# A change to a kernel

A Trainium2 kernel in raw Bass. Each change is traced through the code before it is run; then its result is given, and at the end why.

## The inputs

From the reference program:

~~~python
D_MODEL = 1024
BATCH = 1
SEQ = 512
DEPTH = 1
GRID_W = 64
CTX_LEN = 256
NA_HEADS = 8
NA_HEAD_DIM = 64
NA_WIDTH = NA_HEADS * NA_HEAD_DIM
NA_KH = 8
NA_KW = 16
NA_QB_W = 16
NA_KB_W = NA_QB_W + NA_KW
NA_NCB = GRID_W // NA_QB_W
HG_HEADS = 4
HG_DK = 128
HG_WIDTH = HG_HEADS * HG_DK
HG_CHUNK = 64
MIX_WIDTH = NA_WIDTH + HG_WIDTH
IN_COLS = 3 * NA_WIDTH + 5 * HG_WIDTH
PEER_HEADS = 8
PEER_NKEYS = 128
PEER_EXPERTS = PEER_NKEYS * PEER_NKEYS
PEER_TOPK = 16
PEER_DQ = 256
PEER_BLOCK = 128
N_MOD = 6
EPS = 1e-6
SB_HEADS = 8
SB_HEAD_DIM = 64
SB_WIDTH = SB_HEADS * SB_HEAD_DIM
MLA_HEADS = 8
MLA_NOPE_DIM = 64
MLA_ROPE_DIM = 32
MLA_V_DIM = 64
MLA_Q_RANK = 384
MLA_KV_RANK = 256
MLA_WIDTH = MLA_HEADS * MLA_V_DIM
MLA_QK_DIM = MLA_NOPE_DIM + MLA_ROPE_DIM
Q_BLOCK = 128
ROPE_BASE = 10000.0
SPLITS = (SB_WIDTH, SB_WIDTH, SB_WIDTH, SB_WIDTH,
          MLA_Q_RANK, MLA_KV_RANK, MLA_ROPE_DIM, MLA_WIDTH,
          D_MODEL, D_MODEL)
IN_WIDTH = int(sum(SPLITS))
def setup_inputs(seed=0):
    out = dict(first_inputs(seed))
    for name, value in second_inputs(seed + 1).items():
        if name != "x":
            out[name + "_2"] = value
    return out
def setup_inputs(seed=0):
    import zlib
    import numpy as np
    out = dict(_drawn_inputs(seed))
    spreads = {}
    factors = {'ctx': 2.833,
     'b_mod': 5.407,
     'norm1': 5.118,
     'norm2': 3.796,
     'na_rpb': 8.0,
     'hg_lb': 5.201,
     'hg_norm': 6.613,
     'b_ada_2': 8.0,
     'norm_gain_2': 8.0,
     'q_norm_gain_2': 8.0,
     'w_uq_2': 6.682,
     'kv_norm_gain_2': 8.0,
     'w_ukv_2': 3.224,
     'w_branch_b_2': 3.332,
     'final_norm_gain_2': 2.773}
    for name, (base, spread) in spreads.items():
        noise = np.random.default_rng([zlib.crc32(name.encode()), seed]).standard_normal(out[name].shape)
        drawn = base * np.exp(spread * noise) if base else spread * noise
        out[name] = jnp.asarray(drawn.astype(out[name].dtype))
    for name, factor in factors.items():
        out[name] = (out[name] * factor).astype(out[name].dtype)
    return out
~~~

## The kernel

This version passes the check below. Parts that the changes do not touch are left out, as marked.

~~~python
from contextlib import ExitStack
import numpy as np
import concourse.bass as bass
from concourse import mybir
F32 = mybir.dt.float32
F32R = mybir.dt.float32r
U32 = mybir.dt.uint32
I32 = mybir.dt.int32
ALU = mybir.AluOpType
ACT = mybir.ActivationFunctionType
AX = mybir.AxisListType
P = 128
D = 1024
T = 512
C = 256
KT = D // P
# ... lines 17 to 19 left out
HG = 4
EPS = 1e-6
NEG = -1e30
LOWEST = -3e38
NKEYS, TOPK, PH = 128, 16, 8
CHUNK = 512
SLOTS = 2
# ... lines 27 to 38 left out
def col(k, name, a=0, b=None):
    start, count = COL[name]
    return k.cols[:, start + a:start + (count if b is None else b)]
class Kernel:
    def __init__(self, nc, dram, out):
        self.nc, self.dram, self.out = nc, dram, out
# ... lines 45 to 47 left out
        self.chunk, self.mm, self.kind, self.dest, self.N, self.out = chunk, mm, kind, dest, N, out
        self.act, self.dve, self.after_act, self.after_dve, self.before = act, dve, after_act, after_dve, before
def chain(eng, sem, start=0):
    state = [start]
    def link(ins):
        state[0] += 1
        ins.then_inc(sem, 1)
        eng.wait_ge(sem, state[0])
        return state[0]
    link.state = state
# ... lines 58 to 87 left out
    k.at = {name: i for i, (name, _) in enumerate(s)}
    k.used = {}
    k.issued = 0
def chunk_view(k, name):
    i = k.at[name]
    _, kt, n = k.stream[i][1].shape
    return k.ring[:, i % SLOTS, 0:kt * n].rearrange("p (k n) -> p k n", k=kt)
def chunk_landed(k, eng, name):
    i = k.at[name]
    eng.wait_ge(k.ring_full[i % SLOTS], 16 * (i // SLOTS + 1))
def load_chunks(k, eng, last):
    while k.issued <= min(last, len(k.stream) - 1):
        i = k.issued
        if i >= SLOTS:
            sem, value = k.used[i - SLOTS]
# ... lines 103 to 108 stand in the diff
        def sb(name, shape, dt=F32):
            return ctx.enter_context(nc.sbuf_tensor(name, shape, dt))
        ctxT = sb("ctxT", [P, KT, C])
        hcT = sb("hcT", [P, KT, C])
        vnat = sb("vnat", [P, 4, 512])
# ... lines 114 to 120 stand in the diff
        lbt = sb("lbt", [P, 4, 8])
# ... lines 122 to 124 left out
        squared = k.sem("squared")
# ... lines 126 to 132 stand in the diff
        lbs, lb_exp = k.sem("lb_in"), k.sem("lb_exp")
# ... lines 134 to 136 left out
        def feature_job(chunk, n, tokens, kind, dest):
            w = chunk_view(k, chunk)
            src, N = (hT, T) if tokens == "x" else (hcT, C)
# ... lines 140 to 173 left out
        n_mod = 0
        mods = [f"mod{i}" for i in range(4)] + [f"mod{i}" for i in range(4, 12)] + [f"ada{i}" for i in range(6)]
# ... lines 176 to 178 left out
        block = ctx.enter_context(nc.Block())
        @block.sync
        def _(sp):
            sp.dma_start(k.cols[:], k.dram["cols"]).then_inc(load_cols, 16)
            xv = k.dram["xT"].rearrange("(k p) t -> p k t", p=P)
            for h in range(2):
                sp.dma_start(k.xT[:, 4 * h:4 * h + 4, :], xv[:, 4 * h:4 * h + 4, :]).then_inc(load_x[h], 16)
            sp.dma_start(ctxT[:], k.dram["ctxT"].rearrange("(k p) t -> p k t", p=P)).then_inc(load_c, 16)
            load_chunks(k, sp, k.at["in2"] + 1)
            sp.wait_ge(evac, v_last)
            for c in range(NCB):
                k0 = min(max(QB * c - KB // 4, 0), GW - KB)
# ... lines 191 to 197 stand in the diff
            pool.memset(k.ones[:], 1.0).then_inc(ones_ready, 1)
            pool.memset(k.zeros[:], 0.0).then_inc(consts, 1)
            pool.wait_ge(consts, 1)
            pool.affine_select(out=k.ident[:], in_=k.zeros[:, 0:P], compare_op=ALU.not_equal, fill=1.0, base=0,
                               pattern=[[-1, P]], channel_multiplier=1).then_inc(consts, 1)
        @block.vector
        def _(dve):
# ... lines 205 to 241 left out
            for j, job in enumerate(jobs):
                if job.kind == "silu":
                    n += 1
                    dve.wait_ge(evac, j + 1)
                    dve.tensor_tensor(job.dest, ps[:, j % NB, 0:job.N], sig[:, n % 2, :], ALU.mult).then_inc(gated, 1)
                if j == f_last - 1:
                    dve.wait_ge(evac, f_last)
                    for d in range(2):
                        for h in range(HG):
                            i = 4 * d + h
# ... lines 252 to 261 stand in the diff
            act.activation(sgc[:, 0:16], k.cols[:, 0:16], ACT.Sigmoid).then_inc(sg_c, 1)
            act.wait_ge(lbs, 2)
            act.activation(lbt[:, 0:2, :], lbt[:, 0:2, :], ACT.Exp).then_inc(lb_exp, 1)
# ... lines 265 to 290 left out
        def _(pe):
# ... lines 292 to 298 left out
            for t in range(KT):
# ... lines 300 to 316 stand in the diff
                if job.chunk != now:
                    now = job.chunk
                    chunk_landed(k, pe, now)
                if j >= NB:
                    pe.wait_ge(evac, j - NB + 1)
                    if jobs[j - NB].kind == "silu":
                        pe.wait_ge(gated, silu_before[j - NB])
# ... lines 324 to 331 stand in the diff
    items = [(2 * hp + s, c) for hp in range(4) for c in range(NCB) for s in range(2)]
    N = len(items)
    variant = [0, 1, 1, 2]
    with ExitStack() as ctx:
        def sb(name, shape, dt=F32):
            return ctx.enter_context(nc.sbuf_tensor(name, shape, dt))
# ... lines 338 to 340 left out
        s_sb = sb("s_sb", [P, 3, 512])
# ... lines 342 to 346 left out
        exped, recip, normed = k.sem("na_exp"), k.sem("na_recip"), k.sem("na_normed")
        turned, turned_sb, summed, stored = (k.sem("na_turned"), k.sem("na_turned_sb"), k.sem("na_pv"),
                                             k.sem("na_stored"))
        block = ctx.enter_context(nc.Block())
        @block.sync
        def _(sp):
            for r in range(ROWS):
# ... lines 354 to 359 stand in the diff
            for v, off in enumerate((16, 8, 0)):
                pool.tensor_tensor(bias[:, v].rearrange("p a h m -> p (a h) m"),
                                   toep[:, :, :, off:off + KB].rearrange("p a h m -> p (a h) m"),
                                   mask[:, v, :].unsqueeze(1).to_broadcast([P, ROWS * NH, KB]),
                                   ALU.add).then_inc(table, 1)
        @block.tensor
        def _(pe):
            def scores(i):
# ... lines 368 to 377 left out
            def turn(i):
                pe.wait_ge(normed, i + 1)
                if i >= 2:
                    pe.wait_ge(turned_sb, i - 1)
                for j in range(4):
                    last = pe.transpose(ps[:, 2 + i % 2, j * P:(j + 1) * P], s_sb[:, i % 3, j * P:(j + 1) * P],
                                        k.ident[:])
                last.then_inc(turned, 1)
            def values(i):
# ... lines 387 to 389 left out
                if i % 2 == 0 and pair >= 2:
                    pe.wait_ge(stored, pair - 1)
                a = DH * (h % 2)
                for j in range(4):
                    v = (k.vw[:, 2 * c + j, :] if j < 2 else k.vc[:, j - 2, :])[:, h * DH:(h + 1) * DH]
# ... lines 395 to 400 stand in the diff
                if 0 <= n - 2 < N:
# ... lines 402 to 407 stand in the diff
            for n in range(N + 1):
                if n < N:
                    h, c = items[n]
                    dve.wait_ge(scored, n + 1)
                    if n >= 3:
                        dve.wait_ge(turned, n - 2)
# ... lines 414 to 420 left out
                    dve.tensor_reduce(mx[:, n, 2:3], mx[:, n, 0:2], AX.X, ALU.max, negate=True).then_inc(nmax, 1)
                if n >= 1:
                    i = n - 1
                    dve.wait_ge(exped, i + 1)
                    dve.reciprocal(sums[:, i, 1:2], sums[:, i, 0:1]).then_inc(recip, 1)
# ... lines 426 to 431 stand in the diff
                if n < N:
                    act.wait_ge(nmax, n + 1)
                    act.activation(s_sb[:, n % 3, :], s_sb[:, n % 3, :], ACT.Exp, bias=mx[:, n, 2:3],
                                   accum_out=sums[:, n, 0:1]).then_inc(exped, 1)
                if 0 <= n - 2 < N:
                    i = n - 2
                    act.wait_ge(turned, i + 1)
# ... lines 439 to 448 left out
def phase_hgrn(k):
    nc, ps = k.nc, k.ps
    TILES = T // P
    LEV = 7
    with ExitStack() as ctx:
        def sb(name, shape, dt=F32):
            return ctx.enter_context(nc.sbuf_tensor(name, shape, dt))
        kk = sb("kk", [P, HG, T])
        suf = sb("suf", [P, HG, T])
        qd = sb("qd", [P, 2, HG, T])
        kd = sb("kd", [P, 2, HG, T])
        A = sb("A_diag", [P, HG * TILES, P])
# ... lines 461 to 471 left out
        kk_ready, ready, updated = k.sem("kk_ready"), k.sem("level_ready"), k.sem("level_updated")
# ... lines 473 to 476 left out
        def n_ready(d, s):
            return 19 * d + min(2 * s, 19)
        def n_mm(d, s, half=1):
            return 18 * d + (2 * s + half + 1 if s <= LEV else s + 9)
        def n_upd(d, s):
            return 17 * d + min(2 * s, 17)
        def halves(x, s, d):
            v = x.rearrange("p h t -> p (h t)").rearrange("p (n two m) -> p n two m", two=2, m=1 << (s - 1))
            return v[:, :, d, :], v[:, :, 1 - d, :]
        def totals(pre, s, d):
            m = 1 << (s - 1)
            a, b = halves(pre, s, d)
            at = 0 if d else m - 1
            return [x[:, :, at:at + 1].to_broadcast([P, HG * T // (2 * m), m]) for x in (a, b)]
        block = ctx.enter_context(nc.Block())
        @block.sync
        def _(sp):
            sp.dma_start(pred_f, k.dram["pred"].rearrange("p d s t -> p (d s t)")).then_inc(preds, 16)
        @block.gpsimd
        def _(pool):
            for d in range(2):
# ... lines 498 to 503 left out
                for s in range(1, 11):
# ... lines 505 to 520 left out
                    pre = k.fx[d]
# ... lines 522 to 533 left out
        def _(dve):
# ... lines 535 to 552 left out
            for d in range(2):
                if d:
# ... lines 555 to 560 stand in the diff
                            src = ps[:, 2 * half:2 * half + 2, :].rearrange("p b (i t) -> p (b i) t", t=P)
                            dst = A[:, 8 * half:8 * half + 8, :]
# ... lines 563 to 572 left out
                    else:
# ... lines 574 to 577 left out
# ... lines 578 to 594 stand in the diff
# ... lines 595 to 700 left out
class Norm:
# ... lines 702 to 704 left out
        (self.squared, self.summed, self.mean, self.rooted, self.inverse, self.scaled, self.done) = k.norm_sems
# ... lines 706 to 728 left out
    def act_affine(self, act):
        for t in range(self.tiles):
            act.wait_ge(self.scaled, self.t0 + t + 1)
            extra = {} if self.shift is None else {"bias": self.shift[:, t:t + 1]}
            act.activation(self.dst[:, t, :], self.dst[:, t, :], ACT.Copy if self.shift is None else ACT.Identity,
                           scale=self.gain[:, t:t + 1], **extra).then_inc(self.done, 1)
    def wait(self, eng, tiles=None):
        eng.wait_ge(self.done, self.t0 + (self.tiles if tiles is None else tiles))
def phase_route(k):
# ... lines 738 to 761 stand in the diff
        cdve = k.sem("c_dve_chain")
        out_mm, out_sb, a2_ready = k.sem("out_mm"), k.sem("out_sb"), k.sem("c_gain_ready")
        q_mm, q_sb, keys_in = k.sem("peer_q_mm"), k.sem("peer_q_sb"), k.sem("peer_keys_loaded")
        s_mm, s_ready, s_used = k.sem("peer_s_mm"), k.sem("peer_s_ready"), k.sem("peer_s_used")
# ... lines 766 to 777 stand in the diff
            load_chunks(k, sp, k.at["wq3"])
        @block.gpsimd
        def _(pool):
            pool.iota(io16[:], pattern=[[1, TOPK]], base=0, channel_multiplier=0).then_inc(io_ready, 1)
# ... lines 782 to 795 stand in the diff
            link = chain(dve, cdve)
            dve.scalar_tensor_tensor(a2[:], k.mod[:, 32:40], 1.0, col(k, "norm2"), ALU.add, ALU.mult)\
               .then_inc(a2_ready, 1)
            for n in range(KT):
                dve.wait_ge(out_mm, n + 1)
                dve.scalar_tensor_tensor(k.xT[:, n, :], ps[:, n % 4, :], k.mod[:, 16 + n:17 + n], k.xT[:, n, :],
                                         ALU.mult, ALU.add).then_inc(out_sb, 1)
# ... lines 803 to 868 stand in the diff
            norm.act_square(act)
# ... lines 870 to 890 stand in the diff
                if n % 4 == 0:
                    chunk_landed(k, pe, f"out{n // 4}")
# ... lines 893 to 898 left out
# ... lines 899 to 905 stand in the diff
                    pe.wait_ge(q_sb, n - 3)
                w = chunk_view(k, f"wq{n // 4}")
                for t in range(KT):
# ... lines 909 to 938 stand in the diff
            return ctx.enter_context(nc.sbuf_tensor(name, shape, dt))
# ... lines 940 to 946 stand in the diff
        NI = TB // G
        def turns(eng, body):
            with eng.Fori(0, T // (2 * TB)) as o:
                for half in range(2):
                    with eng.Fori(0, NI) as i:
                        body(o, half, i, o * (2 * NI) + i + half * NI)
# ... lines 953 to 975 stand in the diff
                    if j % 4 == 3:
                        last.then_inc(mixed, 1)
            turns(pe, body)
        @block.scalar
        def _(act):
            def body(o, half, i, n):
                for b in range(4):
                    act.wait_ge(mixed, n * 4 + (b + 5))
                    if b == 0:
                        act.wait_ge(wrote[half], 16 * (o + 1))
                    act.activation(gs[half][:].rearrange("p a t -> p t a")[:, bass.ds(i * G + 4 * b, 4), :],
                                   ps[:, b, :].rearrange("p (t a) -> p t a", a=NKEYS), ACT.Copy).then_inc(evac, 1)
# ... lines 988 to 1009 left out
def phase_experts(k):
    nc, ps = k.nc, k.ps
    GE = EXPERT_TILES
    NG = NKEYS // GE
    with ExitStack() as ctx:
        def sb(name, shape, dt=F32):
            return ctx.enter_context(nc.sbuf_tensor(name, shape, dt))
# ... lines 1017 to 1038 left out
        block = ctx.enter_context(nc.Block())
# ... lines 1040 to 1210 left out
    def add(self, chunk, mm, out, act=None, dve=None, after_act=False, after_dve=0, before=None):
# ... lines 1212 to 1215 left out
        return sum(x.act is not None for x in self.list[:n]), sum(x.dve is not None for x in self.list[:n])
    def run_pe(self, pe, first=0, last=None):
# ... lines 1218 to 1235 left out
    def run_act(self, act, first=0, last=None):
# ... lines 1237 to 1242 left out
    def run_dve(self, dve, first=0, last=None):
# ... lines 1244 to 1255 left out
    nc, ps = k.nc, k.ps
    hT = k.mixT
    with ExitStack() as ctx:
        def sb(name, shape, dt=F32):
            return ctx.enter_context(nc.sbuf_tensor(name, shape, dt))
# ... lines 1261 to 1269 left out
        pos_i, turns = rope_x[:, 0, :].bitcast(I32), rope_s[:, 0, :]
# ... lines 1271 to 1336 left out
        block = ctx.enter_context(nc.Block())
# ... lines 1338 to 1355 left out
        def _(sp):
            R = slice(NOPE, QKD)
            sp.dma_start(pos_i[R], k.dram["positions"].to_broadcast([ROPE, T])).then_inc(rope_in, 16)
            sp.dma_start(k.rope_cols[R], k.dram["rope_cols"]).then_inc(rope_in, 16)
            load_chunks(k, sp, k.at["ukv"] + SLOTS)
        @block.gpsimd
        def _(pool):
            pool.wait_ge(jobs.by_dve, jobs.counts(kpe_job)[1])
            pool.tensor_copy(k.mk[R], k_pe[R].unsqueeze(1).to_broadcast([ROPE, NH, T]))
# ... lines 1365 to 1405 left out
    nc, ps = k.nc, k.ps
    TT = T // P
    items = [(kind, h, i) for kind in ("stick", "soft") for h in range(NH) for i in range(TT)]
    N = len(items)
    NHD = 2 * NH
    with ExitStack() as ctx:
        def sb(name, shape, dt=F32):
            return ctx.enter_context(nc.sbuf_tensor(name, shape, dt))
# ... lines 1414 to 1421 left out
        cdve, ready = k.sem("at_dve_chain"), k.sem("at_ready")
        turned, turned_sb, summed, stored = (k.sem("at_turned"), k.sem("at_turned_sb"), k.sem("at_summed"),
                                             k.sem("at_stored"))
        block = ctx.enter_context(nc.Block())
# ... lines 1426 to 1428 left out
        def _(pool):
            for j, base in enumerate((0, 1)):
                pool.affine_select(out=cmask[:, j, :], in_=k.zeros[:, 0:P], compare_op=ALU.is_gt, fill=NEG,
                                   base=base, pattern=[[-1, P]], channel_multiplier=1).then_inc(made, 1)
# ... lines 1433 to 1535 left out
def phase_merge2(k):
    nc, ps = k.nc, k.ps
    hT = k.mixT
    with ExitStack() as ctx:
        def sb(name, shape, dt=F32):
            return ctx.enter_context(nc.sbuf_tensor(name, shape, dt))
        sg, merged = sb("gates2", [P, KT, T]), sb("merged", [P, KT, T])
        rt = sb("h_root", [P, T])
        weighed, stored = k.sem("b_weighed"), k.sem("out_stored")
# ... lines 1545 to 1577 left out
        block = ctx.enter_context(nc.Block())
        @block.sync
        def _(sp):
            load_chunks(k, sp, k.at["wo1"])
            o = k.out.rearrange("(k p) t -> p k t", p=P)
            for n in range(0, KT, 2):
                norm.wait(sp, n + 2)
                sp.dma_start(o[:, n:n + 2, :], k.mixT[:, n:n + 2, :]).then_inc(stored, 16)
            sp.wait_ge(stored, 16 * (KT // 2))
        @block.vector
        def _(dve):
            jobs.run_dve(dve)
            dve.wait_ge(jobs.by_dve, 3 * KT)
            norm.dve_scale(dve)
        @block.scalar
        def _(act):
            jobs.run_act(act)
            act.wait_ge(jobs.by_dve, 3 * KT)
            norm.act_square(act)
            norm.act_root(act)
            norm.act_affine(act)
        @block.tensor
# ... lines 1600 to 1606 stand in the diff
            k.sq, k.sk, k.sv = (sb(n, [P, 4, T], where=qkv) for n in ("sq", "sk", "sv"))
# ... lines 1608 to 1616 stand in the diff
            if n is None:
                return ctx.enter_context(nc.semaphore(name))
            return [ctx.enter_context(nc.semaphore(f"{name}{i}")) for i in range(n)]
        def sb(name, shape, dt=F32, where=ctx):
            return where.enter_context(nc.sbuf_tensor(name, shape, dt))
        k.sem = sem
        k.norm_sems = [sem(f"norm_{x}") for x in ("squared", "summed", "mean", "rooted", "inverse", "scaled", "done")]
        k.norms, k.norm_tiles = 0, 0
        k.ps = ctx.enter_context(nc.psum_tensor("ps", [P, 8, 512], F32))
# ... lines 1626 to 1630 left out
# ... lines 1631 to 1636 stand in the diff
        with ExitStack() as hg:
# ... lines 1638 to 1643 left out
            with ExitStack() as na:
                k.qT = sb("qT", [P, 4, T], where=na)
                k.kT = sb("kT", [P, 4, T + C], where=na)
# ... lines 1647 to 1663 stand in the diff
# ... lines 1664 to 1696 left out
def kernel(**inputs):
# ... lines 1698 to 1701 left out
    dram = {name[3:]: nc.dram_tensor(name, a.shape, mybir.dt.from_np(a.dtype), kind="ExternalInput").ap()
# ... lines 1703 to 1707 left out
~~~

## The check

Each version is built for the chip and then run in the instruction-level simulator with its race detector on. The run must end, and the outputs must be finite and agree with the reference within bounds. A version can fail by a data race, a semaphore race, a deadlock, NaN or inf, wrong values, a read of memory that it has not written, or a refusal by the build. The simulator fills memory that was never written with NaN and refuses most reads of bytes that still belong to an earlier tile. The race detector takes semaphore waits and drains, with what follows from them, as order. Queue order serves between TensorE's matmuls and transposes, except in the row-tile case below; on another engine it does not order a compute instruction's write after an earlier compute instruction's read, whatever the distance. It also counts as data races, when nothing orders them, two engines on one PSUM bank and 32-partition quadrant, reads included; two matmuls from different row tiles of one tiling mode into one bank and quadrant; and two Pool instructions in which different Q7 cores both read or both write the same 16 partitions, the cores being counted from each operand's start partition. A wait on an engine's compute instruction covers its earlier compute instructions. Most reads of SBUF or PSUM bytes last written under another tensor's name are refused, padding included.

## Change 1, to the kernel above

~~~diff
--- before.py
+++ after.py
@@ -103,6 +103,14 @@
             eng.wait_ge(sem, value)
         eng.dma_start(chunk_view(k, k.stream[i][0]), k.stream[i][1]).then_inc(k.ring_full[i % SLOTS], 16)
         k.issued += 1
+def modulation(k, pe, name, rhs, at, width):
+    chunk_landed(k, pe, name)
+    w = chunk_view(k, name)
+    for n in range(4):
+        for t in range(KT):
+            last = pe.matmul(k.ps[:, 7, at + width * n:at + width * (n + 1)], w[:, t, n * P:(n + 1) * P],
+                             rhs[:, t, :], start=t == 0, stop=t == KT - 1)
+    last.then_inc(k.mod_done, 1)
 def phase_project(k):
     nc, ps = k.nc, k.ps
     with ExitStack() as ctx:
@@ -114,7 +122,7 @@
         rx = sb("rx", [P, T])
         rc = sb("rc", [P, C])
         sig = sb("sig", [P, 2, 512])
-        sc = sb("sc", [P, KT, 2])
+        sc = k.sc
         sgc = sb("sgc", [P, 24])
         m1 = sb("m1", [P, 16, 2])
         a1 = sb("a1", [P, 8, 2])
@@ -126,7 +134,7 @@
         summed = k.sem("a_summed")
         silu_c = k.sem("silu_c")
         sg_c = k.sem("sigmoid_c")
-        mod_done = k.sem("mod_done")
+        mod_done = k.mod_done = k.sem("mod_done")
         root_in, root_out = k.sem("a_root_in"), k.sem("a_root_out")
         scaled, modulated, affine = k.sem("h_scaled"), k.sem("h_modulated"), k.sem("mod_affine")
         proj, evac, gated = k.sem("proj_done"), k.sem("proj_evac"), k.sem("proj_gated")
@@ -191,7 +199,7 @@
                 for r in range(ROWS):
                     sp.dma_start(k.vw[KB * (r % 4):KB * (r % 4) + KB, 2 * c + r // 4, :],
                                  vnat[GW * (r % 2) + k0:GW * (r % 2) + k0 + KB, r // 2, :]).then_inc(moved, 16)
-            load_chunks(k, sp, k.at["ada5"] + SLOTS)
+            load_chunks(k, sp, k.at["in7"] + SLOTS)
             sp.wait_ge(moved, 16 * NCB * ROWS)
         @block.gpsimd
         def _(pool):
@@ -252,10 +260,6 @@
                             for f in (k.fx[d], k.fc[d]):
                                 dve.tensor_scalar(f[:, h, :], f[:, h, :], lbt[:, 1, i:i + 1], lbt[:, 0, i:i + 1],
                                                   ALU.mult, ALU.add)
-            dve.wait_ge(mod_done, n_mod)
-            link(dve.tensor_tensor(k.mod[:], ps[:, 7, 0:96].rearrange("p (j s) -> p j s", s=2)[:, :, 0],
-                                   col(k, "b_mod"), ALU.add))
-            link(dve.tensor_tensor(k.ada[:], ps[:, 7, 96:120], col(k, "b_ada_2"), ALU.add))
         @block.scalar
         def _(act):
             act.wait_ge(load_cols, 16)
@@ -300,17 +304,8 @@
                 last = pe.matmul(ps[:, 6, 0:C], k.ones[:], hcT[:, t, :], start=t == 0, stop=t == KT - 1)
             last.then_inc(summed, 1)
             pe.wait_ge(silu_c, 2)
-            def modulation(names, rhs, first, width):
-                for i, name in enumerate(names):
-                    chunk_landed(k, pe, name)
-                    w = chunk_view(k, name)
-                    for n in range(4):
-                        at = first + width * (4 * i + n)
-                        for t in range(KT):
-                            last = pe.matmul(ps[:, 7, at:at + width], w[:, t, n * P:(n + 1) * P], rhs[:, t, :],
-                                             start=t == 0, stop=t == KT - 1)
-                    last.then_inc(mod_done, 1)
-            modulation([f"mod{i}" for i in range(4)], sc, 0, 2)
+            for i in range(4):
+                modulation(k, pe, f"mod{i}", sc, 8 * i, 2)
             pe.wait_ge(modulated, 2 * KT)
             now = None
             for j, job in enumerate(jobs):
@@ -324,8 +319,6 @@
                 for i, (a, b) in enumerate(job.mm):
                     last = pe.matmul(ps[:, j % NB, 0:job.N], a, b, start=i == 0, stop=i == KT - 1)
                 last.then_inc(proj, 1)
-            modulation([f"mod{i}" for i in range(4, 12)], sc, 32, 2)
-            modulation([f"ada{i}" for i in range(6)], col(k, "c_2").unsqueeze(2), 96, 1)
 def phase_neighbourhood(k):
     nc, ps = k.nc, k.ps
     WIN = ROWS * KB
@@ -354,6 +347,7 @@
                 sp.dma_start(toep[QB * r:QB * r + QB], k.dram["rpb_shifted"][:, ROWS - 1 - r:2 * ROWS - 1 - r])\
                   .then_inc(loaded, 16)
             sp.dma_start(mask[:], k.dram["win_mask"]).then_inc(loaded, 16)
+            load_chunks(k, sp, k.at["ada5"] + SLOTS)
         @block.gpsimd
         def _(pool):
             pool.wait_ge(loaded, 16 * (ROWS + 1))
@@ -395,6 +389,9 @@
                     last = pe.matmul(ps[a:a + DH, 4 + pair % 2, 0:P], v, pT[:, i % 2, j * P:(j + 1) * P],
                                      start=j == 0, stop=j == 3)
                 last.then_inc(summed, 1)
+            mods = [(f"mod{i}", k.sc, 8 * i, 2) for i in range(4, 12)] \
+                + [(f"ada{i}", col(k, "c_2").unsqueeze(2), 96 + 4 * i, 1) for i in range(6)]
+            done = 0
             for n in range(N + 3):
                 if n < N:
                     scores(n)
@@ -402,6 +399,9 @@
                     turn(n - 2)
                 if 0 <= n - 3 < N:
                     values(n - 3)
+                while done < n * len(mods) // (N + 2):
+                    modulation(k, pe, *mods[done])
+                    done += 1
         @block.vector
         def _(dve):
             dve.wait_ge(table, 3)
@@ -426,6 +426,10 @@
                     dve.wait_ge(recip, i + 1)
                     dve.tensor_scalar(s_sb[:, i % 3, :], s_sb[:, i % 3, :], sums[:, i, 1:2], None, ALU.mult)\
                        .then_inc(normed, 1)
+            dve.wait_ge(k.mod_done, 4 + 8 + 6)
+            dve.tensor_tensor(k.mod[:], ps[:, 7, 0:96].rearrange("p (j s) -> p j s", s=2)[:, :, 0],
+                              col(k, "b_mod"), ALU.add)
+            dve.tensor_tensor(k.ada[:], ps[:, 7, 96:120], col(k, "b_ada_2"), ALU.add)
         @block.scalar
         def _(act):
             for n in range(N + 4):
@@ -555,6 +559,17 @@
                     dve.wait_ge(ready, n_ready(0, 9))
                 dve.tensor_scalar(kk[:], k.fx[d][:], -1.0, 1.0, ALU.mult, ALU.add).then_inc(kk_ready, 1)
                 for s in range(10):
+                    if s >= 1:
+                        dve.wait_ge(ready, n_ready(d, s))
+                        pre = k.fx[d]
+                        tot_s, tot_q = totals(pre, s, d)
+                        if s < 9:
+                            side = halves(suf, s, d)[0]
+                            dve.tensor_tensor(side, side, tot_q, ALU.mult).then_inc(updated, 1)
+                        dve.wait_ge(updated, n_upd(d, s) - 1)
+                        side = halves(pre, s, d)[1]
+                        dve.tensor_tensor(side, side, tot_s, ALU.mult).then_inc(updated, 1)
+                        dve.wait_ge(updated, n_upd(d, s))
                     if s <= LEV:
                         for half in range(2):
                             dve.wait_ge(level_mm, n_mm(d, s, half))
@@ -578,17 +593,6 @@
                         else:
                             dve.tensor_copy(aoff[:, :, 2:6, :], ps[:, 0:4, :].rearrange("p h (i t) -> p h i t", t=P))\
                                .then_inc(level_cp, 1)
-                    if s >= 1:
-                        dve.wait_ge(ready, n_ready(d, s))
-                        pre = k.fx[d]
-                        tot_s, tot_q = totals(pre, s, d)
-                        if s < 9:
-                            side = halves(suf, s, d)[0]
-                            dve.tensor_tensor(side, side, tot_q, ALU.mult).then_inc(updated, 1)
-                        dve.wait_ge(updated, n_upd(d, s) - 1)
-                        side = halves(pre, s, d)[1]
-                        dve.tensor_tensor(side, side, tot_s, ALU.mult).then_inc(updated, 1)
-                        dve.wait_ge(updated, n_upd(d, s))
             for h in range(HG):
                 dve.wait_ge(norm_mm, h + 1)
                 dve.tensor_scalar(root[:, h, :], ps[:, h, :], 1.0 / P, EPS, ALU.mult, ALU.add).then_inc(rin, 1)
@@ -738,24 +742,27 @@
     nc, ps = k.nc, k.ps
     TT = T // P
     HH = 2 * PH
+    UH = 4
+    UP = UH // 2
+    UNITS = TT * HH // UH
     with ExitStack() as ctx:
         def sb(name, shape, dt=F32):
             return ctx.enter_context(nc.sbuf_tensor(name, shape, dt))
         qp = sb("peer_q", [P, HH, T])
         keys = sb("peer_keysT", [P, HH, NKEYS])
-        s_sb = sb("peer_s", [P, 2, HH, NKEYS])
-        s_cut = sb("peer_s_cut", [P, HH, NKEYS])
-        val = sb("peer_val", [P, HH, TOPK])
-        ind = sb("peer_ind", [P, HH, TOPK], U32)
-        indf = sb("peer_indf", [P, HH, TOPK])
-        cand = sb("peer_cand", [P, PH, TOPK * TOPK])
+        s_sb = sb("peer_s", [P, 4, UH, NKEYS])
+        s_cut = sb("peer_s_cut", [P, UH, NKEYS])
+        val = sb("peer_val", [P, UH, TOPK])
+        ind = sb("peer_ind", [P, 2, UH, TOPK], U32)
+        indf = sb("peer_indf", [P, UH, TOPK])
+        cand = sb("peer_cand", [P, UP, TOPK * TOPK])
         cand_cut = s_cut[:].rearrange("p (h two) n -> p h (two n)", two=2)
-        top = sb("peer_top", [P, PH, TOPK])
-        pos = sb("peer_pos", [P, PH * TOPK], U32)
-        half = sb("peer_half", [P, 2, PH * TOPK], U32)
-        pick = sb("peer_pick", [P, 2, PH * TOPK, TOPK])
-        sel = sb("peer_sel", [P, 3, PH * TOPK])
-        small = sb("peer_small", [P, 2, PH])
+        top = sb("peer_top", [P, TT, PH, TOPK])
+        pos = sb("peer_pos", [P, UP * TOPK], U32)
+        half = sb("peer_half", [P, 2, UP * TOPK], U32)
+        pick = sb("peer_pick", [P, 2, 2, UP * TOPK, TOPK])
+        sel = sb("peer_sel", [P, TT, 3, PH * TOPK])
+        small = sb("peer_small", [P, 2, TT, PH])
         io16 = sb("io16", [P, TOPK], I32)
         rt = sb("c_root", [P, T])
         a2 = sb("c_gain", [P, 8])
@@ -766,12 +773,19 @@
         io_ready, shifted, exped = k.sem("io_ready"), k.sem("top_shifted"), k.sem("top_exp")
         split, picked, selected = k.sem("pos_split"), k.sem("picked"), k.sem("selected")
         eqs, indexed, ind_cast = k.sem("pick_eq"), k.sem("peer_indexed"), k.sem("peer_ind_cast")
-        turned, stored = k.sem("sel_turned"), k.sem("sel_stored")
+        turned = k.sem("sel_turned")
         norm = Norm(k, k.xT, k.mixT, rt[:], 7, KT, a2, k.mod[:, 24:32])
         k.used[k.at["out0"]], k.used[k.at["out1"]] = (out_mm, 4), (out_mm, 8)
         for i in range(4):
             k.used[k.at[f"wq{i}"]] = (q_mm, 4 * i + 4)
         block = ctx.enter_context(nc.Block())
+        def in_order(queries, scores):
+            for n in range(HH + 1):
+                if n < HH:
+                    queries(n)
+                if n and n % UH == 0:
+                    for tt in range(TT):
+                        scores(TT * (n // UH - 1) + tt)
         @block.sync
         def _(sp):
             sp.dma_start(keys[:], k.dram["keysT"]).then_inc(keys_in, 16)
@@ -782,14 +796,14 @@
             pool.iota(k.io_int[:], pattern=[[1, P]], base=0, channel_multiplier=0).then_inc(io_ready, 1)
             pool.wait_ge(io_ready, 2)
             pool.tensor_copy(k.iota[:], k.io_int[:]).then_inc(io_ready, 1)
-            for tt in range(TT):
-                pool.wait_ge(indexed, tt + 1)
-                pool.tensor_copy(indf[:], ind[:]).then_inc(ind_cast, 1)
-                pool.wait_ge(ind_cast, tt + 1)
+            for u in range(UNITS):
+                pool.wait_ge(indexed, u + 1)
+                pool.tensor_copy(indf[:], ind[:, u % 2]).then_inc(ind_cast, 1)
+                pool.wait_ge(ind_cast, u + 1)
                 for i in range(2):
-                    pool.wait_ge(eqs, 2 * tt + i + 1)
-                    p4 = pick[:, i].rearrange("p (h c) a -> p h c a", h=PH)
-                    pool.tensor_tensor(p4, p4, indf[:, i::2, :].unsqueeze(2).to_broadcast([P, PH, TOPK, TOPK]),
+                    pool.wait_ge(eqs, 2 * u + i + 1)
+                    p4 = pick[:, u % 2, i].rearrange("p (h c) a -> p h c a", h=UP)
+                    pool.tensor_tensor(p4, p4, indf[:, i::2, :].unsqueeze(2).to_broadcast([P, UP, TOPK, TOPK]),
                                        ALU.mult).then_inc(picked, 1)
         @block.vector
         def _(dve):
@@ -803,66 +817,67 @@
             dve.wait_ge(out_sb, KT)
             norm.dve_scale(dve)
             dve.wait_ge(io_ready, 3)
-            for tt in range(TT):
-                s = s_sb[:, tt % 2]
-                dve.wait_ge(s_ready, 4 * tt + 4)
-                if tt:
-                    dve.wait_ge(ind_cast, tt)
-                for h in range(HH):
+            def gather(u):
+                c, tt = divmod(u, TT)
+                dve.wait_ge(picked, 2 * u + 2)
+                for i in range(2):
+                    dve.tensor_reduce(sel[:, tt, i, c * UP * TOPK:(c + 1) * UP * TOPK], pick[:, u % 2, i], AX.X, ALU.add)
+            for u in range(UNITS):
+                c, tt = divmod(u, TT)
+                s = s_sb[:, u % 4]
+                dve.wait_ge(s_ready, u + 1)
+                for h in range(UH):
                     last = dve.max(val[:, h, 0:8], s[:, h, :])
                 link(last)
-                for h in range(HH):
-                    dve.max_index(ind[:, h, 0:8], val[:, h, 0:8], s[:, h, :])
+                if u >= 2:
+                    dve.wait_ge(ind_cast, u - 1)
+                for h in range(UH):
+                    dve.max_index(ind[:, u % 2, h, 0:8], val[:, h, 0:8], s[:, h, :])
                     last = dve.match_replace(s_cut[:, h, :], val[:, h, 0:8], s[:, h, :], LOWEST)
                 last.then_inc(s_used, 1)
-                dve.wait_ge(s_used, tt + 1)
-                for h in range(HH):
+                dve.wait_ge(s_used, u + 1)
+                for h in range(UH):
                     last = dve.max(val[:, h, 8:16], s_cut[:, h, :])
                 link(last)
-                for h in range(HH):
-                    last = dve.max_index(ind[:, h, 8:16], val[:, h, 8:16], s_cut[:, h, :])
+                for h in range(UH):
+                    last = dve.max_index(ind[:, u % 2, h, 8:16], val[:, h, 8:16], s_cut[:, h, :])
                 last.then_inc(indexed, 1)
                 c4 = cand[:].rearrange("p h (a b) -> p h a b", a=TOPK)
-                link(dve.tensor_tensor(c4, val[:, 0::2, :].unsqueeze(3).to_broadcast([P, PH, TOPK, TOPK]),
-                                       val[:, 1::2, :].unsqueeze(2).to_broadcast([P, PH, TOPK, TOPK]), ALU.add))
-                for h in range(PH):
-                    last = dve.max(top[:, h, 0:8], cand[:, h, :])
+                link(dve.tensor_tensor(c4, val[:, 0::2, :].unsqueeze(3).to_broadcast([P, UP, TOPK, TOPK]),
+                                       val[:, 1::2, :].unsqueeze(2).to_broadcast([P, UP, TOPK, TOPK]), ALU.add))
+                best = top[:, tt, c * UP:(c + 1) * UP, :]
+                for h in range(UP):
+                    last = dve.max(best[:, h, 0:8], cand[:, h, :])
                 link(last)
-                p3 = pos[:].rearrange("p (h c) -> p h c", h=PH)
-                for h in range(PH):
-                    dve.max_index(p3[:, h, 0:8], top[:, h, 0:8], cand[:, h, :])
-                    last = dve.match_replace(cand_cut[:, h, :], top[:, h, 0:8], cand[:, h, :], LOWEST)
+                p3 = pos[:].rearrange("p (h c) -> p h c", h=UP)
+                for h in range(UP):
+                    dve.max_index(p3[:, h, 0:8], best[:, h, 0:8], cand[:, h, :])
+                    last = dve.match_replace(cand_cut[:, h, :], best[:, h, 0:8], cand[:, h, :], LOWEST)
                 link(last)
-                for h in range(PH):
-                    last = dve.max(top[:, h, 8:16], cand_cut[:, h, :])
+                for h in range(UP):
+                    last = dve.max(best[:, h, 8:16], cand_cut[:, h, :])
                 link(last)
-                for h in range(PH):
-                    last = dve.max_index(p3[:, h, 8:16], top[:, h, 8:16], cand_cut[:, h, :])
+                for h in range(UP):
+                    last = dve.max_index(p3[:, h, 8:16], best[:, h, 8:16], cand_cut[:, h, :])
                 link(last)
                 dve.tensor_scalar(half[:, 0, :], pos[:], 4, None, ALU.logical_shift_right).then_inc(split, 1)
                 dve.tensor_scalar(half[:, 1, :], pos[:], TOPK - 1, None, ALU.bitwise_and).then_inc(split, 1)
-                dve.wait_ge(split, 2 * tt + 2)
+                dve.wait_ge(split, 2 * u + 2)
                 for i in range(2):
-                    dve.tensor_tensor(pick[:, i], half[:, i, :].unsqueeze(2).to_broadcast([P, PH * TOPK, TOPK]),
-                                      io16[:].unsqueeze(1).to_broadcast([P, PH * TOPK, TOPK]),
+                    dve.tensor_tensor(pick[:, u % 2, i], half[:, i, :].unsqueeze(2).to_broadcast([P, UP * TOPK, TOPK]),
+                                      io16[:].unsqueeze(1).to_broadcast([P, UP * TOPK, TOPK]),
                                       ALU.is_equal).then_inc(eqs, 1)
-                if tt:
-                    dve.wait_ge(turned, tt)
-                g = sel[:, 2, :].rearrange("p (h c) -> p h c", h=PH)
-                dve.tensor_tensor(g, top[:], top[:, :, 0:1].to_broadcast([P, PH, TOPK]), ALU.subtract)\
-                   .then_inc(shifted, 1)
-                dve.wait_ge(exped, tt + 1)
-                link(dve.tensor_reduce(small[:, 0, :], g, AX.X, ALU.add))
-                link(dve.reciprocal(small[:, 1, :], small[:, 0, :]))
-                dve.tensor_tensor(g, g, small[:, 1, :].unsqueeze(2).to_broadcast([P, PH, TOPK]), ALU.mult)\
-                   .then_inc(selected, 1)
-                for i in range(2):
-                    dve.wait_ge(picked, 2 * tt + i + 1)
-                    dve.tensor_reduce(sel[:, i, :], pick[:, i], AX.X, ALU.add).then_inc(selected, 1)
-        def finish(act, tt):
-            act.wait_ge(turned, tt + 1)
-            act.activation(k.selT[:, :, tt * P:(tt + 1) * P], ps[:, 4 + tt % 2, 0:3 * P].rearrange("p (i t) -> p i t", t=P),
-                           ACT.Copy).then_inc(stored, 1)
+                if u:
+                    gather(u - 1)
+            g = sel[:, :, 2, :].rearrange("p t (h c) -> p t h c", h=PH)
+            dve.tensor_tensor(g, top[:], top[:, :, :, 0:1].to_broadcast([P, TT, PH, TOPK]), ALU.subtract)\
+               .then_inc(shifted, 1)
+            gather(UNITS - 1)
+            dve.wait_ge(exped, 1)
+            link(dve.tensor_reduce(small[:, 0], g, AX.X, ALU.add))
+            link(dve.reciprocal(small[:, 1], small[:, 0]))
+            dve.tensor_tensor(g, g, small[:, 1].unsqueeze(3).to_broadcast([P, TT, PH, TOPK]), ALU.mult)\
+               .then_inc(selected, 1)
         @block.scalar
         def _(act):
             act.wait_ge(out_sb, KT)
@@ -870,21 +885,23 @@
             norm.act_root(act)
             act.wait_ge(a2_ready, 1)
             norm.act_affine(act)
-            for n in range(HH):
+            def queries(n):
                 act.wait_ge(q_mm, n + 1)
                 act.activation(qp[:, n, :], ps[:, n % 4, :], ACT.Copy).then_inc(q_sb, 1)
+            def scores(u):
+                act.wait_ge(s_mm, u + 1)
+                if u >= 4:
+                    act.wait_ge(s_used, u - 3)
+                act.activation(s_sb[:, u % 4], ps[:, 4 + u % 3, :].rearrange("p (h n) -> p h n", n=NKEYS),
+                               ACT.Copy).then_inc(s_ready, 1)
+            in_order(queries, scores)
+            act.wait_ge(shifted, 1)
+            g = sel[:, :, 2, :]
+            act.activation(g, g, ACT.Exp).then_inc(exped, 1)
             for tt in range(TT):
-                if tt >= 2:
-                    act.wait_ge(s_used, tt - 1)
-                for b in range(4):
-                    act.wait_ge(s_mm, 4 * tt + b + 1)
-                    act.activation(s_sb[:, tt % 2, 4 * b:4 * b + 4, :], ps[:, b, :].rearrange("p (h n) -> p h n", n=NKEYS),
-                                   ACT.Copy).then_inc(s_ready, 1)
-                if tt:
-                    finish(act, tt - 1)
-                act.wait_ge(shifted, tt + 1)
-                act.activation(sel[:, 2, :], sel[:, 2, :], ACT.Exp).then_inc(exped, 1)
-            finish(act, TT - 1)
+                act.wait_ge(turned, tt + 1)
+                act.activation(k.selT[:, :, tt * P:(tt + 1) * P], ps[:, tt, 0:3 * P].rearrange("p (i t) -> p i t", t=P),
+                               ACT.Copy)
         @block.tensor
         def _(pe):
             for n in range(KT):
@@ -899,7 +916,8 @@
                 last.then_inc(out_mm, 1)
             norm.pe_sum(pe)
             norm.wait(pe)
-            for n in range(HH):
+            pe.wait_ge(keys_in, 16)
+            def queries(n):
                 if n % 4 == 0:
                     chunk_landed(k, pe, f"wq{n // 4}")
                 if n >= 4:
@@ -909,30 +927,26 @@
                     last = pe.matmul(ps[:, n % 4, :], w[:, t, n % 4 * P:(n % 4 + 1) * P], k.mixT[:, t, :],
                                      start=t == 0, stop=t == KT - 1)
                 last.then_inc(q_mm, 1)
-            pe.wait_ge(keys_in, 16)
-            pe.wait_ge(q_sb, HH)
-            def turn(tt):
-                pe.wait_ge(selected, 3 * tt + 3)
-                if tt >= 2:
-                    pe.wait_ge(stored, tt - 1)
+            def scores(u):
+                c, tt = divmod(u, TT)
+                pe.wait_ge(q_sb, UH * c + UH)
+                if u >= 3:
+                    pe.wait_ge(s_ready, u - 2)
+                for i in range(UH):
+                    h = UH * c + i
+                    last = pe.matmul(ps[:, 4 + u % 3, i * P:(i + 1) * P], qp[:, h, tt * P:(tt + 1) * P], keys[:, h, :],
+                                     start=True, stop=True)
+                last.then_inc(s_mm, 1)
+            in_order(queries, scores)
+            pe.wait_ge(selected, 1)
+            for tt in range(TT):
                 for i in range(3):
-                    last = pe.transpose(ps[:, 4 + tt % 2, i * P:(i + 1) * P], sel[:, i, :], k.ident[:])
+                    last = pe.transpose(ps[:, tt, i * P:(i + 1) * P], sel[:, tt, i, :], k.ident[:])
                 last.then_inc(turned, 1)
-            for tt in range(TT):
-                for b in range(4):
-                    if tt:
-                        pe.wait_ge(s_ready, 4 * tt - 3 + b)
-                    for i in range(4):
-                        h = 4 * b + i
-                        last = pe.matmul(ps[:, b, i * P:(i + 1) * P], qp[:, h, tt * P:(tt + 1) * P], keys[:, h, :],
-                                         start=True, stop=True)
-                    last.then_inc(s_mm, 1)
-                if tt:
-                    turn(tt - 1)
-            turn(TT - 1)
 def phase_spread(k):
     nc, ps = k.nc, k.ps
     G = 16
+    B = 8
     TB = 64
     with ExitStack() as ctx:
         def sb(name, shape, dt=F32):
@@ -940,7 +954,7 @@
         one2 = sb("one2", [P, G, P])
         one1 = sb("one1", [P, G, P])
         gs = [sb(f"gates_sb{i}", [P, NKEYS, TB]) for i in range(2)]
-        built, mixed, evac = k.sem("onehots"), k.sem("gates_mm"), k.sem("gates_sb")
+        equal, built, mixed, evac = k.sem("onehot_equal"), k.sem("onehots"), k.sem("gates_mm"), k.sem("gates_sb")
         wrote = [k.sem(f"gates_written{i}") for i in range(2)]
         gates = k.gates.rearrange("a b t -> b a t")
         block = ctx.enter_context(nc.Block())
@@ -953,23 +967,32 @@
         @block.vector
         def _(dve):
             def body(o, half, i, n):
-                for j in range(G):
-                    if j % 4 == 0:
-                        dve.wait_ge(mixed, n * 4 + (j // 4 + 1))
-                    t = n * G + j
-                    dve.tensor_scalar(one2[:, j, :], k.iota[:], k.selT[:, 1, bass.ds(t, 1)], None, ALU.is_equal)
-                    last = dve.tensor_scalar(one1[:, j, :], k.iota[:], k.selT[:, 0, bass.ds(t, 1)],
-                                             k.selT[:, 2, bass.ds(t, 1)], ALU.is_equal, ALU.mult)
-                    if j % 4 == 3:
-                        last.then_inc(built, 1)
-            dve.sem_inc(mixed, 4)
+                for q in range(G // B):
+                    dve.wait_ge(mixed, n * (G // 4) + (q + 1) * (B // 4))
+                    for one, which in ((one2, 1), (one1, 0)):
+                        last = dve.tensor_tensor(one[:, q * B:(q + 1) * B, :],
+                                                 k.iota[:].unsqueeze(1).to_broadcast([P, B, P]),
+                                                 k.selT[:, which, bass.ds(n * G + q * B, B)].unsqueeze(2)
+                                                 .to_broadcast([P, B, P]), ALU.is_equal)
+                    last.then_inc(equal, 1)
+            dve.sem_inc(mixed, G // 4)
             turns(dve, body)
+        @block.gpsimd
+        def _(pool):
+            def body(o, half, i, n):
+                for q in range(G // B):
+                    pool.wait_ge(equal, n * (G // B) + (q + 1))
+                    pool.tensor_tensor(one1[:, q * B:(q + 1) * B, :], one1[:, q * B:(q + 1) * B, :],
+                                       k.selT[:, 2, bass.ds(n * G + q * B, B)].unsqueeze(2)
+                                       .to_broadcast([P, B, P]), ALU.mult).then_inc(built, 1)
+            turns(pool, body)
         @block.tensor
         def _(pe):
             def body(o, half, i, n):
                 for j in range(G):
+                    if j % B == 0:
+                        pe.wait_ge(built, n * (G // B) + (j // B + 1))
                     if j % 4 == 0:
-                        pe.wait_ge(built, n * 4 + (j // 4 + 1))
                         pe.wait_ge(evac, n * 4 + (j // 4 + 1))
                     last = pe.matmul(ps[:, j // 4, (j % 4) * P:(j % 4 + 1) * P], one2[:, j, :], one1[:, j, :],
                                      start=True, stop=True)
@@ -1600,7 +1623,7 @@
         def _(pe):
             jobs.run_pe(pe)
             norm.pe_sum(pe)
-def second_block(k, sb):
+def second_block(k, sb, dbg, stop):
     with ExitStack() as outs:
         k.sz, k.mz = sb("sz", [P, 4, T], where=outs), sb("mz", [P, 4, T], where=outs)
         with ExitStack() as qkv:
@@ -1608,9 +1631,15 @@
             k.mq, k.mk = (sb(n, [P, NH, T], where=qkv) for n in ("mq", "mk"))
             k.mv = sb("mv", [P, 4, T], where=qkv)
             phase_project2(k)
+            if dbg and stop == "F":
+                dbg(k)
+                return
             phase_attend2(k)
+            if dbg and stop == "G":
+                dbg(k)
+                return
         phase_merge2(k)
-def build(nc, dram, out):
+def build(nc, dram, out, stop=None, dbg=None):
     with ExitStack() as ctx:
         k = Kernel(nc=nc, dram=dram, out=out)
         def sem(name, n=None):
@@ -1631,6 +1660,7 @@
         k.zeros = sb("zeros", [P, T])
         k.ident = sb("ident", [P, P])
         k.mod = sb("mod", [P, 48])
+        k.sc = sb("silu_c", [P, KT, 2])
         k.ada = sb("ada", [P, 24])
         k.ring_full = sem("ring_full", SLOTS)
         plan_stream(k)
@@ -1647,17 +1677,33 @@
                 k.vw = sb("vw", [P, 8, 512], where=na)
                 k.vc = sb("vc", [P, 2, 512], where=na)
                 phase_project(k)
-                phase_neighbourhood(k)
+                if stop != "A":
+                    phase_neighbourhood(k)
+                if dbg and stop in ("A", "B1"):
+                    dbg(k)
+                    return
             phase_hgrn(k)
+            if dbg and stop == "B2":
+                dbg(k)
+                return
         k.gates = nc.dram_tensor("gates", [NKEYS, NKEYS, T], F32, kind="Internal").ap()
         with ExitStack() as peer:
             k.selT = sb("selT", [P, 3, T], where=peer)
             k.io_int = sb("io_int", [P, P], I32, where=peer)
             k.iota = sb("iota", [P, P], where=peer)
             phase_route(k)
+            if dbg and stop == "C":
+                dbg(k)
+                return
             phase_spread(k)
+            if dbg and stop == "D":
+                dbg(k)
+                return
         phase_experts(k)
-        second_block(k, sb)
+        if dbg and stop == "E":
+            dbg(k)
+            return
+        second_block(k, sb, dbg, stop)
 def lay_out(inputs):
     f = {n: np.asarray(a) for n, a in inputs.items()}
     def columns(v):
~~~

### Trace

1. The hunks, in order.
- `modulation` becomes a module function (PSUM bank 7, `k.mod_done`). `sc` becomes the persistent `k.sc`, 64 bytes per partition.
- Project: `sp` loads only up to `in7 + SLOTS`; DVE's `k.mod`/`k.ada` sums leave; PE keeps `mod0..3`.
- Neighbourhood: `sp` loads to `ada5 + SLOTS`, PE runs 14 modulations between items, DVE forms `k.mod` and `k.ada`.
- hgrn: the level update moves ahead of the level copies.
- Route: units of 4 half-heads; `s_sb` 4 slots, `ind` and `pick` 2 slots, `indf` one; scores in banks 4 to 6; transposes in banks 0 to 3 at the end.
- Spread: DVE compares 8 tokens at once, Pool multiplies `one1`, new semaphore `equal`.
- `dbg`/`stop` default to None.

2. Modulation counts. N = 4·4·2 = 32, and PE runs n = 0..34 with `while done < n * len(mods) // (N + 2)`. At n = 0 the target is 0, at n = 17 it is 7, at n = 34 it is 14. With the earlier 4 the total is 18, which equals `4 + 8 + 6`. Columns: `mod4` starts at 32, `mod11` ends at 96, `ada5` ends at 120. Does a later `start` destroy the first columns? The Trainium skill's PSUM page says that it clears written-bits, not data, and each group completes before the next begins. The printed neighbourhood banks are 2, 3, 4 and 5; the scores' lines are left out.

3. The ring. Project now ends with `mod4` and `mod5` loaded, if the stream follows the old use order. Neighbourhood's `sp` loads the rest, each waiting on the chunk two before. The plan itself is left out. PE waits `ring_full`, `sp` waits `mod_done`, and neither needs a later DVE step, so no cycle appears. `k.sc` is written by the project phase under its new name and lives in the outer scope. A semaphore also bears the name "silu_c"; nothing printed says that semaphore and tensor names share a space.

4. hgrn. Could Pool overwrite a `qd`/`kd` slot that a matmul still reads? Formerly `updated` of level s followed the copy of s. Now it follows the copy of s-1, whose wait covers the matmuls of s-1. Pool at level s+1 writes the slot last used by s-1 if slots alternate, which is therefore covered. Update s waits for `n_ready(d, s)`: 2 at s = 1, 10 at s = 5, 18 at s = 9 for d = 0. The updates in `pre` and `suf` thus follow their preparatory reads. Whether PE reads them directly is in left-out lines.

5. Route, PE and ACT. Units are 4·16/4 = 16. `queries` use banks 0 to 3 and wait `q_sb >= n-3`. `scores(u)` uses bank 4+u%3 and waits `s_ready >= u-2`: u = 3 waits 1, u = 15 waits 13, the evacuation of unit 12, same bank. ACT waits `s_used >= u-3` for slot u%4: at u = 4 that is 1, unit 0. PE and ACT use the same `in_order`, so after query 4 come scores 0 to 3 on both. The final transposes reuse banks 0 to 3 after `q_sb` 16 and `selected`. These close.

6. Route, DVE alone. `val` is rewritten in unit u+1 after the `link` on the candidate sum, whose wait covers the reads. `pick[:, u % 2]` is rewritten at u; `gather(u - 2)` ran at the end of unit u-1, and unit u's links come between. `ind` slot u%2 waits `ind_cast >= u-1`, the cast of u-2. At u = 2 this is 1, at u = 15 it is 14. All are ordered.

7. Route, Pool. `indf` stayed single: `indf = sb("peer_indf", [P, UH, TOPK])`. The complete Pool loop is printed:
- `pool.wait_ge(indexed, u + 1)`
- `pool.tensor_copy(indf[:], ind[:, u % 2])`, incrementing `ind_cast`
- `pool.wait_ge(ind_cast, u + 1)`
- two `tensor_tensor` that read `indf[:, i::2, :]`, each after `eqs`, incrementing `picked`.
Is the copy of unit 1 ordered after unit 0's two reads of `indf`? The reads signal only `picked` 1 and 2. Pool waits on no `picked`. The order would have to arrive through `indexed >= 2`.

8. DVE up to `indexed` 2. Unit 0: `indexed` 1, candidate work, `split`, `eqs` 1 and 2, and `if u: gather(u - 1)` is skipped. Unit 1: waits `s_ready >= 2`, the link, `s_used >= 2`, the link, then `last.then_inc(indexed, 1)`. The first `picked` wait is in `gather(0)`, at the end of unit 1, after that increment. So `indexed` 2 can arrive with both unit 0 multiplies still reading. `s_ready` comes from ACT, which waits on `s_mm` and `s_used` only, so it carries no `picked` either.

9. A middle and the last trip. At u = 8 the increment to 9 follows `gather(6)`, `picked >= 14`, while unit 7's reads give 15 and 16. `ind_cast >= 7` there covers Pool only up to the cast of unit 6. At u = 15, `indexed` 16 follows `gather(13)`, `picked >= 28`, and unit 14 gives 29 and 30. The gap is one unit in every trip. In the old loop DVE waited both `picked` increments of trip tt before it raised `indexed` for tt+1; moving the gather behind the next unit removes that edge.

10. Does Pool's own queue close it? The check says that off TensorE queue order does not order a compute instruction's write after an earlier compute instruction's read. Each Q7 core owns its 16 partitions, per the Trainium skill's GPSIMD page, and would probably work in order in practice, but no wait or drain supplies the edge the detector requires. The bytes truly overlap: the copy writes all of `indf`, and the reads take the even and odd rows.

11. Spread. `mixed` is seeded with 4. DVE at n = 0 waits 2 and 4; at n = 1, q = 0 it waits 6, meaning PE finished tokens 0 to 7. `equal` is raised after both compares, Pool multiplies in place, and PE waits `built` 1, 2, up to 64 at n = 31. `one2` reaches PE through `equal` then `built`. The Pool operands are float32 in SBUF, so they are legal. No fault here.

12. Forecast. The neighbourhood, hgrn and spread changes appear ordered in their printed lines. In route, Pool's `tensor_copy` into `indf` for u = 1 is unordered against unit 0's multiplies, and no schedule supplies the missing edge. Values would probably still be right, so the expected first failure is the race detector's report of a write after read on `peer_indf`. The left-out lines are the remaining uncertainty.

Verdict before the run: it fails with a data race (chance of passing: 6 in 100).

### Result

The version failed with a data race.

~~~text
RaceCondition: Single-core race (core 0)
WRITE(peer_indf) without proper synchronization with prior op READ(peer_indf) which is Pool instruction #57, but this WRITE is only synchronized with Pool instructions through #56.
Prior Instruction I-3336 :  PL TensorTensor wait:S[pick_eq]>=1 out=[dt.float32@peer_pick_set:[[2048, 128], [1, 512]]] in=[dt.float32@peer_pick_set:[[2048, 128], [1, 512]], dt.float32@peer_indf_set:[[64, 128], [32, 2], [0, 16], [1, 16]]] op=AluOpType.mult  update:S[picked]++1
Current Instruction I-3340 :  PL TensorCopy wait:S[peer_indexed]>=2 out=[dt.float32@peer_indf_set:[[64, 128], [1, 64]]] in=[dt.uint32@peer_ind_set+64:[[128, 128], [1, 64]]]  update:S[peer_ind_cast]++1
~~~

## Trying a fix

Steps 7 to 10 found this fault. The message's WRITE is unit 1's `tensor_copy`, waiting `peer_indexed` 2; the READ is #57, unit 0's `i = 0` multiply. The copy needs `picked` 2u, and Pool's own wait supplies it without restoring DVE's early gather.

~~~diff
--- before.py
+++ after.py
@@ -799,4 +799,6 @@
             for u in range(UNITS):
                 pool.wait_ge(indexed, u + 1)
+                if u:
+                    pool.wait_ge(picked, 2 * u)
                 pool.tensor_copy(indf[:], ind[:, u % 2]).then_inc(ind_cast, 1)
                 pool.wait_ge(ind_cast, u + 1)
~~~

Before the copy of unit u, exactly 2u multiplies have been issued, so the wait covers both reads of unit u-1 and cannot ask for a later one. Their `eqs` precede `gather(u - 1)`, so no cycle forms. No space is added. The printed `pick`, `ind`, `s_sb` and spread reuse count out correctly. The remaining risk is a second fault, later in route or in spread, that this race hid. Chance of passing: 86 in 100.

The patched version passed the check.

The pass confirms that `picked` was the missing edge, and it showed no further fault under the check; the patched version was not run on a chip. The patch cures the fault: `2 * u` is the number of earlier multiplies, the last two of which read what the copy overwrites. It gives up any overlap of that copy with unit u-1's multiplies. A second `indf` slot would keep it, since `indexed` u+1 already follows `gather(u - 2)`.

## Why change 1 failed

The check's rule decides: off TensorE, queue order does not order a compute instruction's write after an earlier compute instruction's read. Before the change, DVE's two `picked` waits at the end of each trip protected the single `indf`.

By the GPSIMD page a core starts its next instruction once it finishes its share, and these operands share one core-to-partition map, so likely only the checker objects.

The trace in hindsight. The forecast was right. Steps 7 and 8 decided it, and step 9's counts, 14 against 15 and 16, and 28 against 29 and 30, recount correctly.

Step 8's "waits on `s_mm` and `s_used` only" is false: ACT also waits on `q_mm` in `queries`, and on `s_used` only from u = 4. Nothing it has waited for by unit 1 carries `picked`. Step 9's "in every trip" is false for u = 0, which has no earlier reads.

Steps 3 and 4 leaned on left-out lines: the stream plan and Pool's alternation of `qd`/`kd` slots. The patched version keeps that code, the shared `silu_c` name and the spread phase, and its pass settles those doubts for the check.

To carry over. When a consumer's wait is moved behind the next unit's signal, check each buffer that the producing engine rewrites, counting its slots: the removed edge may have been all that ordered its rewrite after its own earlier reads.
